# A change to a kernel

A Trainium2 kernel in raw Bass. Each change is traced through the code before it is run; then its result is given, and at the end why.

## The inputs

From the reference program:

~~~python
D_MODEL = 1024
BATCH = 1
SEQ = 256
DEPTH = 2
DEC_BATCH = 8
DEC_SEQ = 8
PAST_LEN = 2048
PAGE_SIZE = 128
A_HEADS = 8
A_HEAD = 64
A_WIDTH = A_HEADS * A_HEAD
LORA_W = 64
LORA_A = 64
LORA_G = 160
SHIFT_W = 3 * A_WIDTH + LORA_W + LORA_A + LORA_G
A_SPLITS = [A_WIDTH, 2 * A_WIDTH, 3 * A_WIDTH, 3 * A_WIDTH + LORA_W, 3 * A_WIDTH + LORA_W + LORA_A]
GN_EPS_A = 64e-5
B_HEADS = 8
B_DK = 64
B_DV = 128
B_QK = B_HEADS * B_DK
B_V = B_HEADS * B_DV
RET_W = 2 * B_QK + 2 * B_V
RET_CHUNK = 128
ROPE_BASE = 10000.0
GN_EPS_B = 1e-5
IN_W = SHIFT_W + RET_W + 2 * D_MODEL
D_FF = -(-8 * D_MODEL // (3 * 256)) * 256
RMS_EPS = 1e-6
kernel_name = 'hybrid_rwkv7_retention_decoder'
_drawn_inputs = setup_inputs
def setup_inputs(seed: int = 0) -> dict:
    key = jax.random.key(seed)
    ks = jax.random.split(key, 32)
    f32 = jnp.float32
    nrm = lambda k, shape, s: jax.random.normal(k, shape, f32) * s
    gain = lambda k, shape: 1.0 + 0.05 * jax.random.normal(k, shape, f32)
    return {
        'x_prompt': nrm(ks[0], (BATCH, SEQ, D_MODEL), 1.0),
        'x_sample': nrm(ks[1], (DEC_BATCH, DEC_SEQ, D_MODEL), 1.0),
        'state_wkv': nrm(ks[2], (DEPTH, DEC_BATCH, A_HEADS, A_HEAD, A_HEAD), 0.1),
        'state_ret': nrm(ks[3], (DEPTH, DEC_BATCH, B_HEADS, B_DK, B_DV), 0.1),
        'state_shift': nrm(ks[4], (DEPTH, DEC_BATCH, SHIFT_W), 1.0),
        'norm_mix_pre': gain(ks[5], (DEPTH, D_MODEL)),
        'w_in': nrm(ks[6], (DEPTH, D_MODEL, IN_W), D_MODEL ** -0.5),
        'mu_shift': jax.random.uniform(ks[7], (DEPTH, SHIFT_W), f32),
        'w0': jax.random.uniform(ks[8], (DEPTH, A_WIDTH), f32, -6.0, 0.0),
        'lora_w_up': nrm(ks[9], (DEPTH, LORA_W, A_WIDTH), 0.5 * LORA_W ** -0.5),
        'a0': nrm(ks[10], (DEPTH, A_WIDTH), 0.3),
        'lora_a_up': nrm(ks[11], (DEPTH, LORA_A, A_WIDTH), 0.5 * LORA_A ** -0.5),
        'lora_g_up': nrm(ks[12], (DEPTH, LORA_G, A_WIDTH), LORA_G ** -0.5),
        'k_k': 0.85 + 0.02 * jax.random.normal(ks[13], (DEPTH, A_WIDTH), f32),
        'k_a': gain(ks[14], (DEPTH, A_WIDTH)),
        'r_k': nrm(ks[15], (DEPTH, A_HEADS, A_HEAD), 0.1),
        'gn_a_gain': gain(ks[16], (DEPTH, A_WIDTH)),
        'gn_a_bias': nrm(ks[17], (DEPTH, A_WIDTH), 0.02),
        'w_out_a': nrm(ks[18], (DEPTH, A_WIDTH, D_MODEL), A_WIDTH ** -0.5),
        'gn_b_gain': gain(ks[19], (DEPTH, B_V)),
        'gn_b_bias': nrm(ks[20], (DEPTH, B_V), 0.02),
        'w_out_b': nrm(ks[21], (DEPTH, B_V, D_MODEL), B_V ** -0.5),
        'w_o': nrm(ks[22], (DEPTH, D_MODEL, D_MODEL), D_MODEL ** -0.5),
        'norm_mix_post': gain(ks[23], (DEPTH, D_MODEL)),
        'norm_ffn_pre': gain(ks[24], (DEPTH, D_MODEL)),
        'w_ffn_gate': nrm(ks[25], (DEPTH, D_MODEL, D_FF), D_MODEL ** -0.5),
        'w_ffn_up': nrm(ks[26], (DEPTH, D_MODEL, D_FF), D_MODEL ** -0.5),
        'w_ffn_down': nrm(ks[27], (DEPTH, D_FF, D_MODEL), D_FF ** -0.5),
        'norm_ffn_post': gain(ks[28], (DEPTH, D_MODEL)),
    }
def setup_inputs(seed=0):
    import zlib
    import numpy as np
    out = dict(_drawn_inputs(seed))
    spreads = {}
    factors = {'gn_a_bias': 3.285, 'gn_b_bias': 2.971}
    for name, (base, spread) in spreads.items():
        noise = np.random.default_rng([zlib.crc32(name.encode()), seed]).standard_normal(out[name].shape)
        drawn = base * np.exp(spread * noise) if base else spread * noise
        out[name] = __import__('jax').numpy.asarray(drawn.astype(out[name].dtype))
    for name, factor in factors.items():
        out[name] = (out[name] * factor).astype(out[name].dtype)
    return out
~~~

## The kernel

This version passes the check below. Parts that the changes do not touch are left out, as marked.

~~~python
import numpy as np
import concourse.bass as bass
from concourse import mybir
from concourse.alu_op_type import AluOpType as ALU
from contextlib import ExitStack
DEPTH, D, KT = 2, 1024, 8
TP, NSEQ, SEQ_S = 256, 8, 8
TS = NSEQ * SEQ_S
T = TP + TS
HP, C = 4, 64
NST = HP + 1
NCHUNK = TP // C
# ... lines 13 to 19 left out
T_WOA, T_WOB, T_WO, T_GU, T_DOWN, NT = 55, 59, 67, 75, 119, 141
G_WOA, G_WOB, G_WO, G_GU, G_DOWN, NG = 55, 63, 71, 79, 123, 131
RING, EARLY, OPEN = 3, 6, 5
# ... lines 23 to 40 left out
M_X1T, M_X1, M_STRT, M_STR, M_INC, M_LT, M_LOW, M_RST = 0, 64, 128, 256, 384, 512, 576, 832
NMK = M_RST + T
R_D, R_DS, R_DQ, R_DK, R_KE, R_QX, NRC = 0, 2048, 2304, 2816, 2832, 2864, 2928
GAMMA8 = [float((1.0 - 2.0 ** (-5.0 - h)) ** 8) for h in range(8)]
LORA = (0, 4, 1, 5, 2, 6, 3, 7, 8, 9, 10, 11)
ZPLAN = [("za", j) for j in range(6)] + [("act", 0)] + [("za", j) for j in (6, 7)] + [("lora", i) for i in range(4)] + [("za", 8)] \
    + [("lora", i) for i in range(4, 8)] + [("za", 9), ("kk", 0)] + [("lora", i) for i in range(8, 12)] \
# ... lines 48 to 75 stand in the diff
V_AT, A_AT, P_AT = ({op: i + 1 for i, op in enumerate(ops)} for ops in (V_OPS, A_OPS, P_OPS))
SEQ = [("w", 0), ("u", 0), ("ys", 0), ("w", 1), ("u", 1), ("as0", SAMPLE), ("ys", 1), ("w", 2), ("as1", SAMPLE), ("u", 2),
       ("as2", SAMPLE), ("ys", 2), ("as3", SAMPLE), ("w", 3), ("w", SAMPLE), ("u", 3), ("u", SAMPLE), ("ys", 3), ("y", SAMPLE),
       ("s0", SAMPLE), ("s1", SAMPLE), ("s2", SAMPLE), ("s3", SAMPLE)]
V_FIRST = max(j for j, _ in PIECE_AT.values()) + 1
FILL_AFTER = {("w", 0): [("turn", 0)], ("u", 0): [("turn", 1)], ("ys", 0): [("tile", 4)], ("w", 1): [("turn", 2)],
              ("u", 1): [("turn", 3)], ("ys", 1): [("tile", 5)], ("w", 2): [("turn", 4)], ("ys", 2): [("tile", 6)],
              ("as3", SAMPLE): [("turn", 5)], ("w", 3): [("tile", 7)], ("w", SAMPLE): [("turn", 6)], ("u", 3): [("turn", 7)]}
# ... lines 84 to 90 left out
TAIL_USES = [n for n in TAIL if n[0] not in ("s", "gate")]
# ... lines 92 to 109 left out
def program(nc, x_t, wts, pvec, lora, shift0, fixed, rmask, trig, rconst, wkv_st, ret_d, ret_t,
# ... lines 111 to 115 left out
    with ctx:
# ... lines 117 to 121 left out
        def at(name, kb, cols, dt=F32):
            assert kb * KB + cols * 4 <= 126 * KB
            return nc.alloc_sbuf_tensor_at(name, [128, cols], dt, offset=int(arena_base + kb * KB))
# ... lines 125 to 139 left out
        sig, cs, p_in, p_prev, p_inv, a_gate, kk, tmp4 = (at(n, 5 * i, 4 * T) for i, n in enumerate(
            ("sig", "cs", "p_in", "p_prev", "p_inv", "a_gate", "kk", "tmp4")))
        xt, makt, e_sq, m_sq = (at(n, 5 * i, 1280) for i, n in enumerate(("xt", "makt", "e_sq", "m_sq")))
        x_sq, v_st = at("x_sq", 113.75, 1280), at("v_st", 119, 1280)
# ... lines 144 to 158 stand in the diff
        asr = at("asr", 36, 512)
        p_sq = [at("p_sq0", 40, 1280), at("p_sq1", 45, 1280)]
# ... lines 161 to 167 stand in the diff
        cos_sin = at("cos_sin", 113.75, 2 * T)
        rot_tmp = at("rot_tmp", 116.25, T)
        v_tok = at("v_tok", 38, 2560)
        retp = [at("retp", 36, 384), at("retp_last", 123.5, 128)]
# ... lines 172 to 192 left out
        core = [ctx.enter_context(nc.psum_tensor(f"core{i}", [128, 512], F32)) for i in range(5)]
# ... lines 194 to 196 left out
        def bank(g):
# ... lines 198 to 208 left out
        def many(n, *names, unit=1):
            return [Signal(name, n, unit) for name in names]
# ... lines 211 to 243 left out
        ret_upd_evac, = many(2 * HP, "ret_upd_evac")
        state_begun, = many(1, "state_begun")
        lora_done, lora_evac = many(12, "lora_done", "lora_evac")
        kk_sum, kk_max, bonus_sum, mean_a, cent_a, squared_a, var_a, log_a = many(
# ... lines 248 to 254 stand in the diff
        round_p, = many(len(P_OPS), "round_p")
        old_decayed, = many(HP, "old_decayed")
        aside_done, aside_evac = many(len(ASIDE), "aside_done", "aside_evac")
        seq_done, = many(len(SEQ), "seq_done")
# ... lines 259 to 297 left out
        def c4(t):
            return t[:, 0:4 * T].rearrange("p (c t) -> p c t", c=4)
        def ch(t, c, lo=0, hi=T):
            return t[:, c * T + lo:c * T + hi]
        def stream(t, s):
            if s < HP:
                return t[:, s * T:s * T + TP].rearrange("p (m t) -> p m t", m=4)
            return c4(t)[:, :, TP:T]
        def pairs(t, s, w):
            return t[:, s * 4 * w:(s + 1) * 4 * w].rearrange("p (m c) -> p m c", m=4)
        def step_mats(t, c, w):
# ... lines 309 to 314 stand in the diff
            return t.rearrange("p m (a c) -> p m a c", a=2)[:, :, i, :]
        def gate_of(j):
            return ch((s_gate, s_ga, s_gb)[(j - T_GATE) // 8], (j - T_GATE) % 8)
# ... lines 318 to 323 left out
        def bc(ap, axis, n):
            shape = list(ap.shape)
            return ap.unsqueeze(axis).broadcast_to(shape[:axis] + [n] + shape[axis:])
        ident, blk, pick, ones = (fx[:, o:o + 128] for o in (F_ID, F_BLK, F_PICK, F_ONES))
        i2 = fx[:, F_I2:F_I2 + C]
# ... lines 329 to 335 left out
        def kind(s, o):
            return o + C * (s == HP)
        def made(layer, op):
            if op in V_AT:
                return round_v(layer, V_AT[op])
            return round_a(layer, A_AT[op])
        def emptied(layer, job):
            name, lv, s = job
# ... lines 344 to 347 left out
        def round_bank(job):
            return banks[(JOB_AT[job] - 1) % ROUND_BANKS]
        block = ctx.enter_context(nc.Block())
        @block.sync
        def _(sp):
# ... lines 353 to 361 left out
            def swaps(layer):
                sp.wait_ge(*round_v(layer, len(V_OPS)))
                sp.wait_ge(*round_p(layer, len(P_OPS)))
                sp.dma_start(cos_sin[:, :], trig).then_inc(trig_loaded.sem, 16)
                for i in range(4):
                    to, of = 32 * i, 32 * (i ^ 1)
                    sp.dma_start(qk_rot[to:to + 32, :], qk_raw[of:of + 32, :]).then_inc(qk_swapped.sem, 16)
# ... lines 369 to 377 left out
        def _(pool):
            def plus_one(t, s):
                return pool.tensor_tensor(pairs(t, s, C), pairs(t, s, C), bc(i2, 1, 4), ALU.add)
            def by_seq(t):
                return t.rearrange("p m (s t) -> p m s t", s=NSEQ)
            pool.memset(h_hi[:, 8 * T:].bitcast(F32), 0.0).then_inc(pad_ready, 1)
# ... lines 384 to 389 stand in the diff
                        pool.wait_ge(*made(layer, op))
                        plus_one(xt, s).then_inc(round_p.sem, 1)
                    elif name == "x":
# ... lines 393 to 399 stand in the diff
                    elif name == "p":
                        pool.wait_ge(*made(layer, ("m", 0, s)))
                        if lv >= 3:
                            pool.wait_ge(*round_done(layer, JOB_AT["e", lv - 2, s]))
                        pool.tensor_tensor(pairs(p_sq[lv % 2], s, C), pairs(m_sq, s, C), mask(M_LOW + C * (lv - 1)), ALU.mult)\
                            .then_inc(round_p.sem, 1)
# ... lines 406 to 413 stand in the diff
                    steps[0] += 1
                    ins.then_inc(pool_step.sem, 1)
                def rotate(i):
                    if i in (0, HP):
                        both = cos_sin[:, :].rearrange("p (a t) -> p a t", a=2)
                        link(pool.tensor_tensor(both, both, bc(root[:, :], 1, 2), ALU.mult))
# ... lines 420 to 423 left out
                    pool.tensor_tensor(ch(qk_rot, i), ch(qk_rot, i), rot_tmp[:, :], ALU.add).then_inc(rotated.sem, 1)
# ... lines 425 to 430 left out
                pool.wait_ge(*seq_done(layer, SEQ_AT["as3", SAMPLE]))
                for h in range(HP):
                    s3 = s0_st[:, h * 512:(h + 1) * 512].rearrange("p (s c) -> p s c", s=NSEQ)
                    pool.tensor_tensor(s3, s3, bc(seq_decay[:, h * NSEQ:(h + 1) * NSEQ], 2, C), ALU.mult).then_inc(old_decayed.sem, 1)
                for i in range(6, 8):
                    rotate(i)
                for i in range(HP):
                    pool.wait_ge(*squared_a(layer, i + 1))
                    pool.tensor_tensor(ch(y_a, i), ch(y_a, i), ch(g_a, i), ALU.mult).then_inc(y_gated.sem, 1)
                for hp in range(HP):
                    pool.wait_ge(*v_summed(layer, hp + 1))
                    if hp == 0:
                        pool.wait_ge(*seq_done(layer, SEQ_AT["s3", SAMPLE]))
# ... lines 444 to 448 left out
                    pool.tensor_tensor(v_cent[hp % 2][:, 512:640].rearrange("p (a d) -> p a d", a=1),
                                       v_sample(hp).rearrange("p (a d) -> p a d", a=1), bc(sums[:, 4:5], 2, 128), ALU.add).then_inc(v_centred.sem, 1)
                assert steps[0] == POOL_STEPS, steps
        @block.scalar
        def _(act):
            act.dma_start(pv[:, :].rearrange("p (d n) -> p d n", d=DEPTH), pvec.rearrange("d p n -> p d n")).then_inc(vec_loaded, 16)
            act.dma_start(fx[:, :], fixed).then_inc(fixed_loaded, 16)
            def load_consts(layer):
                act.dma_start(lora_w[:, :], lora[layer]).then_inc(lora_loaded.sem, 16)
                act.dma_start(shift_in[:, :], shift0[layer]).then_inc(shift_loaded.sem, 16)
                act.dma_start(mk[:, :], rmask).then_inc(mask_loaded.sem, 16)
# ... lines 460 to 465 left out
            made = [0]
            def high_all(upto):
                while made[0] <= min(upto, DEPTH * NT - 1):
# ... lines 469 to 472 left out
                    act.activation(w_hi[n % RING][:, :], w_raw[n % RING][:, :], ACT.Copy).then_inc(hi_ready.sem, 1)
                    made[0] += 1
            def open_x(layer, k, gain, ready):
                for c in range(KT):
                    ready(c)
                    act.activation(ch(h_hi, c), ch(x, c), ACT.Copy, scale=vec_of(layer)(gain, c)).then_inc(h_high.sem, 1)
# ... lines 479 to 489 left out
            for layer in range(DEPTH):
# ... lines 491 to 505 left out
                def x_root(k):
                    act.wait_ge(*x_partial(layer, k))
                    act.activation(acc[:, :], core[0][:, 0:T], ACT.Copy).then_inc(x_parted.sem, 1)
# ... lines 509 to 522 left out
                def lora_out(n):
                    i = LORA[n]
                    act.wait_ge(*lora_done(layer, n + 1))
                    ps = core[n % 5][:, 0:T]
# ... lines 527 to 532 left out
                    ins.then_inc(lora_evac.sem, 1)
                def keys(_):
                    act.wait_ge(*zs_ready(layer, 7))
                    for i in range(HP):
                        act.activation(ch(kk, i), ch(zs, 3 + i), ACT.Copy, scale=vec("k_k", i)).then_inc(kk_made.sem, 1)
                    act.wait_ge(*kk_made(layer, HP))
                    act.activation(tmp4[:, :], kk[:, :], ACT.Square).then_inc(kk_sq.sem, 1)
# ... lines 540 to 542 left out
                def qk(j):
                    act.wait_ge(*finished(layer, j))
                    high(j + RING)
                    act.activation(ch(qk_raw, j - T_QK), bank(j)[:, 0:T], ACT.Copy).then_inc(dense_evac_a.sem, 1)
# ... lines 547 to 559 left out
                act.wait_ge(*b_ready(layer, 1))
                act.dma_start(s0_st[:, :], wkv_st[layer]).then_inc(s0st_loaded.sem, 16)
                def values(j):
# ... lines 563 to 567 left out
                    act.activation(v_f[(j - T_V) % len(v_f)][:, :], bank(j)[:, 0:T], ACT.Copy).then_inc(v_feat.sem, 1)
                for i, slot in enumerate(ROUNDS, 1):
                    for job in map(named, slot.split()):
                        if not on_act(job):
                            continue
                        name, lv, s = job
# ... lines 574 to 581 stand in the diff
                        act.activation(to, round_bank(job)[:, 0:256].rearrange("p (m c) -> p m c", m=4), ACT.Copy).then_inc(round_a.sem, 1)
                    if i in PIECE_AT and PIECE_AT[i][1][1] == KT:
                        values(T_V + PIECE_AT[i][0])
                def turned_values(h):
                    act.wait_ge(*v_turned(layer, h + 1))
                    vt = v_tok[:, 0:2048].rearrange("p (b c) -> p b c", b=2)
                    act.activation(vt[:, :, h * 128:(h + 1) * 128], core[4][:, 0:256].rearrange("p (b c) -> p b c", b=2), ACT.Copy)
                    own = slice(C * (h % 2), C * (h % 2) + C)
                    act.activation(v_sample(h // 2)[own], core[4][own, 256:384], ACT.Copy).then_inc(v_tok_ready.sem, 1)
                def aside(name, c):
                    act.wait_ge(*aside_done(layer, ASIDE_AT[name, c]))
                    b, o = seq_place(name, c)
                    ps = banks[b][:, o:o + 256].rearrange("p (m c) -> p m c", m=4)
# ... lines 595 to 602 left out
                    act.activation(to, ps, ACT.Copy).then_inc(aside_evac.sem, 1)
# ... lines 604 to 617 left out
                act.wait_ge(*seq_evac(layer, EVAC_AT["u", SAMPLE]))
# ... lines 619 to 621 left out
                act.dma_start(wkv_p[layer], s_st[:, :]).then_inc(wkvp_stored.sem, 16)
                act.wait_ge(*seq_evac(layer, EVAC_AT["y", SAMPLE]))
# ... lines 624 to 632 left out
                for what, i in TAIL:
# ... lines 634 to 638 left out
                    elif what == "mean":
                        act.wait_ge(*cent_a(layer, i + 1))
                        act.activation(ch(sq_a, i), ch(y_a, i), ACT.Square).then_inc(squared_a.sem, 1)
# ... lines 642 to 649 left out
                act.activation(sq_a[:, :], sq_a[:, :], ACT.Exp, scale=-0.5).then_inc(root_a.sem, 1)
                act.wait_ge(*seq_evac(layer, EVAC_AT["s3", SAMPLE]))
# ... lines 652 to 694 left out
                for i in range(8):
                    if i % 2 == 0:
                        act.wait_ge(*yb_done(layer, i // 2 + 1))
                    act.activation(ch(h_hi, i), o_of(i), ACT.Copy).then_inc(yb_high.sem, 1)
                    high(T_WOA + 2 + i // 2)
                high(T_WO + 2 - 1)
                def project_out(before, after, group0, gain, k):
                    for c in range(8):
# ... lines 703 to 705 left out
                        act.activation(ch(sq8_mixed if k == 1 else sq8, c), bank(g)[:, 0:T], ACT.Square).then_inc(y_squared.sem, 1)
                        act.activation(ch(y_out, c), bank(g)[:, 0:T], ACT.Copy, scale=vec(gain, c)).then_inc(dense_evac_a.sem, 1)
# ... lines 708 to 742 left out
        def _(dve):
# ... lines 744 to 760 left out
            for layer in range(DEPTH):
                vec = vec_of(layer)
                steps = [0]
                def link(ins):
                    steps[0] += 1
                    ins.then_inc(dve_step.sem, 1)
                    dve.wait_ge(*dve_step(layer, steps[0]))
# ... lines 768 to 776 left out
                def norm_add(k, added, lows, after=None):
# ... lines 778 to 793 left out
                    for i, (lo, hi) in enumerate(X_GROUPS):
# ... lines 795 to 797 left out
                        dve.tensor_tensor(xs, xs, y, ALU.add).then_inc(added.sem, 1)
# ... lines 799 to 815 left out
                def shifted(j):
# ... lines 817 to 819 left out
                    dve.tensor_tensor(z[:, 1 + TP:ZW].rearrange("p (s t) -> p s t", s=NSEQ)[:, :, 1:],
                        *(t[:, TP:T].rearrange("p (s t) -> p s t", s=NSEQ) for t in (bank(j), root)), ALU.mult).then_inc(dense_evac_v.sem, 1)
# ... lines 822 to 828 left out
                    dve.scalar_tensor_tensor(ch(zs, j, TP, T).rearrange("p (s t) -> p s t", s=NSEQ), seqs(diff), vec("mu", j), seqs(z),
                        ALU.mult, ALU.add).then_inc(zs_ready.sem, 1)
# ... lines 831 to 836 left out
                dve.wait_ge(*lora_evac(layer, 8))
# ... lines 838 to 851 left out
                zk, zr, zv = (zs[:, o * T:(o + 4) * T] for o in (3, 7, 11))
                dve.wait_ge(*kk_sq(layer, 1))
                dve.wait_ge(*lora_evac(layer, 8))
# ... lines 855 to 858 left out
                for i in range(HP):
                    dve.scalar_tensor_tensor(ch(bonus, i), ch(zr, i), vec("r_k", i), ch(zk, i), ALU.mult, ALU.mult).then_inc(bonus_in.sem, 1)
                    dve.wait_ge(*bonus_in(layer, i + 1))
                dve.wait_ge(*exp_ready(layer, 1))
                pi4, pp4, pn4 = c4(p_in), c4(p_prev), c4(p_inv)
                link(dve.tensor_copy(chunk_decay[:, :].rearrange("p (h m) -> p h m", h=HP), pi4[:, :, C - 1:TP:C]))
                link(dve.tensor_copy(seq_decay[:, :].rearrange("p (h s) -> p h s", h=HP), pi4[:, :, TP + SEQ_S - 1:T:SEQ_S]))
                def both(out_of, a, b, last=True):
                    for lo, hi, s0, s1 in ((0, TP, 0, HP), (TP, T, HP, NST)):
                        u, v = (t[:, :, lo:hi].rearrange("p h (m c) -> p h m c", c=C) for t in (a, b))
                        ins = dve.tensor_tensor(out_of(s0, s1), u, v, ALU.mult)
# ... lines 870 to 884 stand in the diff
                for i in range(HP):
                    dve.wait_ge(*bonus_sum(layer, i + 1))
                    dve.tensor_tensor(ch(bonus, i), core[i][:, 0:T], ch(zv, i), ALU.mult).then_inc(bonus_out.sem, 1)
# ... lines 888 to 897 stand in the diff
                        low(layer, T_V + LOW_AT[i])
                    if on_act(job):
                        continue
                    name, lv, s = job
# ... lines 902 to 913 stand in the diff
                            masked(m_sq, p64, kind(s, M_STR))
                    elif name == "e":
                        masked(e_sq, p64, M_LT)
                    else:
                        t = pairs(xt if name == "dt" else x_sq, s, C)
                        dve.tensor_tensor(t, t, p64, ALU.subtract).then_inc(round_v.sem, 1)
                dve.wait_ge(*round_v(layer, len(V_OPS)))
# ... lines 921 to 934 left out
                def after_step(step):
# ... lines 936 to 938 left out
                    if name == "w":
                        if c == 0:
                            dve.tensor_copy(h4(w), pv64("w'", c)).then_inc(seq_evac.sem, 1)
                        else:
                            dve.wait_ge(*aside_evac(layer, ASIDE_AT["w'", c]))
                            dve.tensor_tensor(h4(w), pv64("w", c), h4(w_vs if c == SAMPLE else w_v), ALU.add).then_inc(seq_evac.sem, 1)
                    elif name == "u":
                        dve.tensor_scalar(h4(u), pv64("u", c), -1.0, None, ALU.mult).then_inc(seq_evac.sem, 1)
                        if c == SAMPLE:
                            dve.wait_ge(*seq_evac(layer, EVAC_AT["u", SAMPLE]))
                    elif name == "ys":
# ... lines 950 to 955 left out
                        else:
                            link(dve.tensor_tensor(h4(s_st), pv64("s", c), h4(s_v), ALU.add))
                        dve.tensor_tensor(h4(s_st), h4(s_st), decay, ALU.mult).then_inc(seq_evac.sem, 1)
                        y = c4(y_a)[:, :, c * C:(c + 1) * C]
                        dve.tensor_tensor(y, y, pv64("y", c), ALU.add).then_inc(seq_evac.sem, 1)
                    elif name == "as3":
                        dve.tensor_copy(asr[:, :], core[2][:, :]).then_inc(seq_evac.sem, 1)
                        for h in range(2):
                            spread(h, v_exp, pairs(v_st, HP, C)[:, h, :])
# ... lines 965 to 971 stand in the diff
                        st = s0_st[:, h * 512:(h + 1) * 512]
                        dve.wait_ge(*old_decayed(layer, h + 1))
                        for q in range(2):
                            part = st[:, 256 * q:256 * q + 256]
                            link(dve.tensor_tensor(part, part, of_v[q][:, 0:256], ALU.add))
                            ins = dve.tensor_tensor(part, part, of_u[q][:, 0:256], ALU.add)
# ... lines 978 to 981 left out
                def gate_bonus(i):
                    dve.scalar_tensor_tensor(ch(bonus, i), ch(bonus, i), vec("gna_b", i), ch(g_a, i), ALU.add, ALU.mult).then_inc(bonus_gated.sem, 1)
# ... lines 984 to 989 left out
                def gate(j):
                    dve.wait_ge(*finished(layer, j))
                    dve.tensor_tensor(gate_of(j), bank(j)[:, 0:T], root[:, :], ALU.mult).then_inc(dense_evac_v.sem, 1)
                def make_qexp(hp):
                    dve.wait_ge(*rotated(layer, hp + 1))
                    q4 = bc(ch(qk_rot, hp, TP, T).rearrange("p (j t) -> p j t", j=4), 2, 4)
                    m4 = bc(rc_small[:, R_QX - R_DQ:NRC - R_DQ].rearrange("p (a t) -> p a t", a=4), 1, 4)
                    dve.tensor_tensor(q_exp[:, :].rearrange("p (j a t) -> p j a t", j=4, a=4), q4, m4, ALU.mult).then_inc(qexp_ready.sem, 1)
                    dve.wait_ge(*qexp_ready(layer, hp + 1))
                for what, i in TAIL_V:
# ... lines 1000 to 1005 left out
                    elif what == "mean":
                        ps = core[TAIL_USES.index((what, i)) % 2][:, 0:T]
                        dve.wait_ge(*mean_a(layer, i + 1))
                        dve.scalar_tensor_tensor(ch(y_a, i), ps, -1.0 / C, ch(y_a, i), ALU.mult, ALU.add).then_inc(cent_a.sem, 1)
# ... lines 1010 to 1028 left out
                def finish_ya(i):
# ... lines 1030 to 1036 left out
                    split(ch(ya_hi, i), ch(ya_lo, i), ch(y_a, i)).then_inc(ya_ready.sem, 1)
# ... lines 1038 to 1116 left out
                for g in range(G_WOA, G_WOB):
                    dve.wait_ge(*finished(layer, g))
                    t = ch(s_ga, g - G_WOA)
                    dve.tensor_tensor(t, bank(g)[:, 0:T], t, ALU.mult).then_inc(dense_evac_v.sem, 1)
# ... lines 1121 to 1132 left out
                for c in range(8):
                    g = G_WOB + c
                    dve.wait_ge(*finished(layer, g))
                    dve.tensor_tensor(tmp1[:, :], bank(g)[:, 0:T], ch(s_gb, c), ALU.mult).then_inc(dense_evac_v.sem, 1)
# ... lines 1137 to 1147 left out
                for q in range(FK // 2):
                    g = G_GU + 4 * q
                    for i, t in ((0, silu_g[0]), (2, silu_g[1]), (1, up_g[0]), (3, up_g[1])):
                        dve.wait_ge(*finished(layer, g + i))
                        dve.tensor_tensor(t[:, :], bank(g + i)[:, 0:T], root[:, :], ALU.mult).then_inc(dense_evac_v.sem, 1)
# ... lines 1153 to 1163 left out
                made = [T_DOWN + EARLY]
# ... lines 1165 to 1172 left out
        def _(pe):
            pe.wait_ge(fixed_loaded, 16)
            pe.wait_ge(pad_ready, 2)
            for layer in range(DEPTH):
                def mm(out, lhsT, rhs, start=True, stop=True):
                    return pe.matmul(out, lhsT, rhs, start=start, stop=stop)
                def open_bank(g):
# ... lines 1180 to 1185 left out
                    elif g == T_GATE + 6:
                        pe.wait_ge(*seq_evac(layer, EVAC_AT["s3", SAMPLE]))
# ... lines 1188 to 1218 left out
                def x_sum(k, half):
                    pe.wait_ge(*x_squared(layer, (k - 1) * KT + 4 * half + 4))
# ... lines 1221 to 1228 left out
                def opening(j0, g0, high, ready, first, order):
                    for k, i, *rest in order:
# ... lines 1231 to 1237 left out
                        whole, lo, both = bank(g)[:, 0:T], rest == ["low"], rest == []
# ... lines 1239 to 1254 left out
                def lora_mm(n):
# ... lines 1256 to 1259 left out
                    if n >= 5:
                        pe.wait_ge(*lora_evac(layer, n - 4))
                    ps, c = core[n % 5][:, 0:T], (i % 4) * 128
# ... lines 1263 to 1274 left out
                for what, i in ZPLAN:
# ... lines 1276 to 1280 left out
                    elif what == "sum":
                        pe.wait_ge(*kk_sq(layer, 1))
                        pe.wait_ge(*lora_evac(layer, 12))
# ... lines 1284 to 1293 left out
                def halves(out, lhsT, rhs, start=True, stop=True):
                    mm(out[0:C], lhsT[0:C], rhs[0:C], start, stop)
                    return mm(out[C:2 * C], lhsT[C:2 * C], rhs[C:2 * C], start, stop)
                def across(out, lhsT, rhs, start=True, stop=True):
                    mm(out[C:2 * C], lhsT[0:C], rhs[0:C], start, stop)
                    return mm(out[0:C], lhsT[C:2 * C], rhs[C:2 * C], start, stop)
                waited = {}
                def need(signal):
                    sem, value = signal
                    if waited.get(sem.name, -1) < value:
                        pe.wait_ge(sem, value)
                        waited[sem.name] = value
                def operands(job):
                    name, lv, s = job
                    if name == "e":
                        need(masked_by_pool(layer, "p", lv, s) if lv else made(layer, ("m", 0, s)))
                        need(made(layer, ("dt", lv - 1, s)) if lv else masked_by_pool(layer, "xt", 0, s))
                    elif name in ("dt", "d"):
                        need(made(layer, ("e", lv, s)))
                        need(made(layer, ("d", lv - 1, s)) if lv else masked_by_pool(layer, "x", 0, s))
                    elif name in ("tk", "tb") and s == HP:
# ... lines 1315 to 1320 stand in the diff
                    b128 = slice((4 * s + m) * 128, (4 * s + m + 1) * 128)
                    b64 = slice((4 * s + m) * C, (4 * s + m + 1) * C)
                    of = slice(m * C, (m + 1) * C)
                    ps, ps64 = bank[:, m * 128:(m + 1) * 128], bank[:, of]
# ... lines 1325 to 1340 stand in the diff
                        return turned(ps64, x_sq[:, b64], e_sq[:, b64])
                    return halves(ps64, e_sq[:, b64], x_sq[:, b64])
                pe.wait_ge(*bonus_out(layer, HP))
                for i, slot in enumerate(ROUNDS, 1):
                    pair = [named(t) for t in slot.split()]
                    for job in pair:
                        n = JOB_AT[job] - 1
                        if n >= ROUND_BANKS:
                            need(emptied(layer, JOBS[n - ROUND_BANKS]))
                        elif n == len(core):
                            pe.wait_ge(*evacuated_by(layer, T_V - 1))
# ... lines 1352 to 1359 stand in the diff
                def turn(h):
                    pe.wait_ge(*v_feat(layer, h + 1))
                    if h:
# ... lines 1363 to 1384 left out
                for name, c in SEQ:
                    w, u = (wu_s, wu_s) if c == SAMPLE else (w_st, u_st)
                    def mat(t, h, w):
                        return step_mats(t, c, w)[:, h, :]
                    def out(what, h):
                        b, o = seq_place(what, c)
                        return banks[b][:, o + h * C:o + (h + 1) * C]
                    def col(t, h):
                        return t[:, h * C:(h + 1) * C]
                    def beside(h):
                        for what, cc in BESIDE.get((name, c), []):
                            b, o = seq_place(what, cc)
                            ps = banks[b][:, o + h * C:o + (h + 1) * C]
# ... lines 1398 to 1401 left out
                            else:
                                ins = across(ps, step_mats(tok, cc, 128)[:, h, 0:C], step_mats(v_st, cc, C)[:, h, :])
# ... lines 1404 to 1407 left out
                        if first > 1:
                            pe.wait_ge(*aside_evac(layer, first - 1))
                    if name in ("as0", "as1", "as2", "as3"):
# ... lines 1411 to 1417 stand in the diff
                            if s % 2 == 0:
                                beside(s // 2)
                            ins = halves(o3[:, :, toks], col(s0_st, h * NSEQ + s), a3[:, :, toks])
                        done(ins)
                    elif name == "w":
                        if c == SAMPLE:
                            evac("as3", c)
                            pe.wait_ge(*aside_evac(layer, ASIDE_AT["y'", SAMPLE]))
                        elif c:
                            evac("ys", c - 1)
# ... lines 1428 to 1436 stand in the diff
                    elif name == "u":
                        evac("w", c)
                        for h in range(HP):
                            beside(h)
                            ins = halves(out("u", h), mat(xt, h, C), col(w, h))
                        done(ins)
                    elif name in ("ys", "y"):
                        evac("u", c)
# ... lines 1445 to 1451 stand in the diff
                            for h in range(HP):
                                ins = halves(out("s", h), mat(tok, h, 128)[:, C:2 * C], col(u, h))
                        done(ins)
# ... lines 1455 to 1459 left out
                def sample_state(h):
# ... lines 1461 to 1466 left out
                    tk = step_mats(tok, SAMPLE, 128)[:, h, :]
# ... lines 1468 to 1473 left out
                for what, i in TAIL:
# ... lines 1475 to 1484 left out
                    ps = core[use % 2][:, 0:T]
                    if what == "mean":
                        if i == 0:
                            evac("y", SAMPLE)
                        mm(ps, blk, ch(y_a, i)).then_inc(mean_a.sem, 1)
                    else:
                        pe.wait_ge(*squared_a(layer, i + 1))
                        mm(ps, blk, ch(sq_a, i)).then_inc(var_a.sem, 1)
# ... lines 1493 to 1519 left out
                for hp in range(HP):
# ... lines 1521 to 1538 left out
                    for u in range(2):
                        for j in range(4):
                            of = slice((2 * j + u) * 128, (2 * j + u + 1) * 128)
# ... lines 1542 to 1552 left out
                    for par in range(2):
                        ps, s2 = core[3 + par], st[:, par * 384:(par + 1) * 384]
                        mm(ps[:, 0:TP], vc[par], s2[:, 0:TP], True, False)
                        mm(ps[:, 128:TP], vc[2 + par], s2[:, TP:384], False, True)
                    both = core[3][:, TP:TP + 2 * TS]
                    mm(both, vc[4], sts[:, :], True, False)
                    mm(both, cross[:, :], rc_small[:, hp * 128:(hp + 1) * 128], False, True).then_inc(mixed.sem, 1)
# ... lines 1560 to 1615 left out
def constants():
# ... lines 1617 to 1641 left out
    for lv in range(1, 5):
# ... lines 1643 to 1662 left out
    j, of, tok = p // 32, p % 32 // 16, p // 32 * 16 + p % 16
# ... lines 1664 to 1673 left out
def layout(v):
# ... lines 1675 to 1701 left out
    last = lg[:, 128:].reshape(DEPTH, 32, 4, 128).transpose(0, 2, 1, 3).reshape(DEPTH, 128, 128)
# ... lines 1703 to 1739 left out
~~~

## The check

Each version is built for the chip and then run in the instruction-level simulator with its race detector on. The run must end, and the outputs must be finite and agree with the reference within bounds. A version can fail by a data race, a semaphore race, a deadlock, NaN or inf, wrong values, a read of memory that it has not written, or a refusal by the build. The simulator fills memory that was never written with NaN and refuses most reads of bytes that still belong to an earlier tile.

## Change 1, to the kernel above

~~~diff
--- before.py
+++ after.py
@@ -48,28 +48,27 @@
     + [("za", j) for j in range(10, 13)] + [("sum", 0)] + [("za", 13), ("za", 14)]
 SAMPLE = NCHUNK
 FLIP = (1, 2, 3)
-ROUNDS = ("vt0", "mt0 mx1", "mt1 mx2", "mt2 mx3", "mt3 kt0", "m0 kt1", "m1 kt2", "m2 kt3", "m3 e01", "mt4 e02", "e00 e03",
-          "m4 kt4", "tb0 dt01", "d01 tk0", "dt00 dt02", "d00 dt03", "d02 e11", "d03 tk1", "e10 e12", "e04 dt11", "dt10 e13",
-          "d10 dt12", "d11 tk2", "d12 dt13", "d13 e21", "e20 e22", "dt04 tk3", "d04 e23", "dt20 dt21", "d20 dt22", "d21 dt23",
-          "d22 tk4", "d23 e31", "e30 e32", "e14 vt1", "dt30 e33", "d30 dt31", "d31 dt32", "d32 dt33", "d33 vt2", "e40 e41",
-          "dt14 e42", "tb1 vt3", "dt40 e43", "tb2 dt41", "tb3 dt42", "tb4 vt4", "dt43")
+ROUNDS = ("vt0 vt4", "ma1 mx1", "mb1 mx2", "ma2 mx3", "mb2 ka0", "ma3 kb0", "mb3 ka1", "m1 kb1", "m2 ka2", "ma0 kb2", "mb0 ka3",
+          "m3 kb3", "m0 e01", "mt4 e02", "m4 e03", "e00 dt01", "d01 dt02", "d02 dt03", "dt00 e11", "d03 e12", "d00 e13", "e04 kt4",
+          "e10 dt11", "d11 dt12", "d12 dt13", "dt04 tk4", "dt10 e21", "d13 e22", "d10 e23", "d04 vt1", "e20 dt21", "d21 dt22", "d22 dt23",
+          "e14 vt2", "dt20 e31", "d23 e32", "d20 e33", "e30 dt31", "d31 dt32", "d32 dt33", "dt30 e41", "d33 e42", "d30 e43", "e40 dt41",
+          "dt14 dt42", "tb4 dt43", "dt40 vt3")
 THIRDS = ((0, 3), (3, 6), (6, 8))
-PIECE_AT = {at: (n // 3, THIRDS[n % 3]) for n, at in enumerate((2, 5, 8, 12, 16, 20, 24, 28, 32, 37, 42, 48))}
-LOW_AT = {10: 1, 18: 2, 30: 3, 42: 4}
+PIECE_AT = {at: (n // 3, THIRDS[n % 3]) for n, at in enumerate((4, 8, 12, 15, 19, 22, 26, 29, 33, 37, 40, 44))}
+LOW_AT = {12: 1, 20: 2, 31: 3, 42: 4}
 ROUND_BANKS = 6
-MASKS = ("xt0", "x1", "xt1", "x2", "xt2", "x3", "xt3", "x0", "p10", "p20", "p11", "p21", "p12", "p22", "p13", "p23", "xt4", "x4",
-         "p14", "k4", "b4", "kt0", "kt1", "p31", "p30", "p32", "p33", "kt2", "p41", "p40", "p42",
-         "p43", "kt3", "kt4")
+MASKS = ("x1", "xt1", "x2", "xt2", "x3", "xt3", "xt0", "p11", "p12", "x0", "p13", "xt4", "p10", "x4", "k4", "p21", "p22", "p23",
+         "p20", "p14", "b4", "kt0", "kt1", "p31", "p32", "p33", "p30", "kt2", "p41", "p42", "p43", "p40", "kt3", "kt4")
 def named(text):
     name = text.rstrip("0123456789")
     ns = [int(t) for t in text[len(name):]]
     return name, ns[0] if len(ns) == 2 else 0, ns[-1]
 def on_act(job):
     name, lv, s = job
-    return name in ("vt", "kt", "tk", "tb") or (name == "e" and lv > 0) or (name == "m" and s in FLIP)
+    return name in ("vt", "kt", "ka", "kb", "tk", "tb") or (name == "e" and lv > 0) or (name == "m" and s in FLIP)
 JOBS = [named(t) for slot in ROUNDS for t in slot.split()]
 JOB_AT = {j: i + 1 for i, j in enumerate(JOBS)}
-PARTS = {"mt": ("xt", "mrb"), "m": ("x", "m"), "mx": ("x",)}
+PARTS = {"mt": ("xt", "mrb"), "ma": ("xt_a", "mrb_a", "tok_a"), "mb": ("xt", "mrb", "tok_b"), "m": ("x", "m"), "mx": ("x",)}
 V_OPS = [(part, lv, s) for name, lv, s in JOBS if not on_act((name, lv, s)) for part in PARTS.get(name, (name,))]
 A_OPS = [j for j in JOBS if on_act(j)]
 P_OPS = [named(t) for t in MASKS]
@@ -144,15 +143,17 @@
         zpad = at("zpad", 40, ZA * ZW)
         tok = at("tok", 50, 2560)
         lora_w = at("lora_w", 60, 1152)
-        ar = at("ar", 60, 2560)
-        b_st, k_st = at("b_st", 70, 1280), at("k_st", 75, 1280)
+        rb = at("rb", 60, 2560)
+        a_st, k_st = at("a_st", 70, 1280), at("k_st", 75, 1280)
+        eye = at("eye", 80, C)
+        rai = at("rai", 60, 7680)
         zs = at("zs", 80, ZA * T)
         mrb, mrk = at("mrb", 83.75, 1280), at("mrk", 88.75, 1280)
         diff = at("diff", 104, ZW)
         g_a, bonus = at("g_a", 99, 1280), at("bonus", 104, 1280)
         shift_in = at("shift_in", 125, ZA * NSEQ)
         mk = at("mk", 109, NMK)
-        w_st, u_st, s_st = at("w_st", 80, 256), at("u_st", 81, 256), at("s_st", 82, 256)
+        w_st, u_st, s_st = at("w_st", 80.25, 256), at("u_st", 81.25, 256), at("s_st", 82.25, 256)
         s0_st = at("s0_st", 24, 2048)
         v_f = [at("v_f0", 32, T), at("v_f1", 33.25, T), at("v_f2", 34.5, T), at("v_f3", 48, T)]
         wu_s = at("wu_s", 98, 256)
@@ -161,7 +162,7 @@
         k_dec, b_dec = at("k_dec", 36, 256), at("b_dec", 37, 256)
         w_v, s_v, w_vs = (at(n, kb, 256) for n, kb in (("w_v", 94), ("s_v", 95), ("w_vs", 96)))
         v_exp, u_exp = [at("v_exp0", 20, 256), at("v_exp1", 21, 256)], [at("u_exp0", 22, 256), at("u_exp1", 23, 256)]
-        y_a, sq_a = at("y_a", 70, 1280), at("sq_a", 75, 1280)
+        y_a, sq_a = at("y_a", 75, 1280), at("sq_a", 70, 1280)
         ret0 = [at("ret0_first", 0, 1024), at("ret0_rest", 20, 3072)]
         rc_small = at("rc_small", 4, NRC - R_DQ)
         qk_rot = at("qk_rot", 10, 8 * T)
@@ -248,7 +249,7 @@
             HP, "kk_sum", "kk_max", "bonus_sum", "mean_a", "cent_a", "squared_a", "var_a", "log_a")
         kk_root, root_a = many(1, "kk_root", "root_a")
         kk_made, bonus_gated, y_gated = many(HP, "kk_made", "bonus_gated", "y_gated")
-        k_ready, b_ready = many(1, "k_ready", "b_ready")
+        k_ready, b_ready, eye_ready = many(1, "k_ready", "b_ready", "eye_ready")
         round_done, = many(len(JOBS), "round_done")
         round_v, = many(len(V_OPS), "round_v")
         round_a, = many(len(A_OPS), "round_a")
@@ -309,6 +310,12 @@
             if c == SAMPLE:
                 return pairs(t, HP, w)
             return t[:, 0:HP * 4 * w].rearrange("p (s m c) -> p s m c", s=HP, m=4)[:, :, c, :]
+        def two(t, s, half, w):
+            return t[:, (4 * s + 2 * half) * w:(4 * s + 2 * half + 2) * w].rearrange("p (m c) -> p m c", m=2)
+        def row(s, m, n):
+            j = 4 * s + m
+            d = 2560 - C * j
+            return rai[:, 2 * C * j:2 * C * j + n * d].rearrange("p (x d) -> p x d", x=n)[:, :, 0:C]
         def h4(t, w=C):
             return t[:, 0:4 * w].rearrange("p (m c) -> p m c", m=4)
         def ar_of(t, i):
@@ -384,6 +391,8 @@
             pool.memset(h_lo[:, 8 * T:].bitcast(F32), 0.0).then_inc(pad_ready, 1)
             pool.wait_ge(fixed_loaded, 16)
             for layer in range(DEPTH):
+                pool.wait_ge(*lora_evac(layer, len(LORA)))
+                pool.tensor_copy(eye[:, :], i2).then_inc(eye_ready.sem, 1)
                 for op in P_OPS:
                     name, lv, s = op
                     if name == "xt":
@@ -393,7 +402,7 @@
                         pool.wait_ge(*made(layer, op))
                         plus_one(x_sq, s).then_inc(round_p.sem, 1)
                     elif name == "kt":
-                        pool.wait_ge(*made(layer, op))
+                        pool.wait_ge(*made(layer, op if s == HP else ("kb", 0, s)))
                         for t, o in ((makt, M_STRT), (mrk, M_INC)):
                             ins = pool.tensor_tensor(pairs(t, s, C), pairs(t, s, C), mask(kind(s, o)), ALU.mult)
                         ins.then_inc(round_p.sem, 1)
@@ -406,8 +415,8 @@
                     else:
                         if name == "k":
                             pool.wait_ge(*b_ready(layer, 1))
-                        t, dec = (k_st, k_dec) if name == "k" else (b_st, b_dec)
-                        pool.tensor_tensor(by_seq(h4(dec)), by_seq(pairs(t, s, C)),
+                        of, dec = (pairs(k_st, s, C), k_dec) if name == "k" else (ar_of(pairs(rb, s, 128), 1), b_dec)
+                        pool.tensor_tensor(by_seq(h4(dec)), by_seq(of),
                                            bc(seq_decay[:, :].rearrange("p (h s) -> p h s", h=HP), 3, SEQ_S), ALU.mult).then_inc(round_p.sem, 1)
                 steps = [0]
                 def link(ins):
@@ -574,8 +583,14 @@
                         act.wait_ge(*round_done(layer, JOB_AT[job]))
                         if name == "kt":
                             p128 = round_bank(job)[:, :].rearrange("p (m c) -> p m c", m=4)
-                            act.activation(pairs(makt, s, C), ar_of(p128, 0), ACT.Copy)
-                            act.activation(pairs(mrk, s, C), ar_of(p128, 1), ACT.Copy).then_inc(round_a.sem, 1)
+                            act.activation(pairs(mrk, s, C), ar_of(p128, 0), ACT.Copy)
+                            act.activation(pairs(makt, s, C), ar_of(p128, 1), ACT.Copy).then_inc(round_a.sem, 1)
+                            continue
+                        if name in ("ka", "kb"):
+                            p192, half = round_bank(job)[:, 0:384].rearrange("p (m x c) -> p m x c", m=2, x=3), name == "kb"
+                            act.activation(two(mrk, s, half, C), p192[:, :, 0, :], ACT.Copy)
+                            act.activation(two(makt, s, half, C), p192[:, :, 1, :], ACT.Copy)
+                            act.activation(two(tok, s, half, 128)[:, :, 0:C], p192[:, :, 2, :], ACT.Copy).then_inc(round_a.sem, 1)
                             continue
                         to = {"vt": pairs(v_st, s, C), "m": pairs(m_sq, s, C), "e": pairs(e_sq, s, C),
                               "tk": pairs(tok, s, 128)[:, :, 0:C], "tb": pairs(tok, s, 128)[:, :, C:2 * C]}[name]
@@ -870,15 +885,15 @@
                         if s0 == 0 or last:
                             link(ins)
                     return ins
-                def in_ar(i):
+                def in_rb(i):
                     def out(s0, s1):
-                        t = ar[:, s0 * 512:s1 * 512].rearrange("p (h m a c) -> p h m a c", a=2, c=C, m=4 if s0 == 0 else 1)
+                        t = rb[:, s0 * 512:s1 * 512].rearrange("p (h m a c) -> p h m a c", a=2, c=C, m=4 if s0 == 0 else 1)
                         return t[:, :, :, i, :]
                     return out
                 def in_st(t):
                     return lambda s0, s1: t[:, s0 * 256:s1 * 256].rearrange("p (h m c) -> p h m c", c=C, m=4 if s0 == 0 else 1)
                 low(layer, T_QK + 4)
-                both(in_ar(1), c4(zr), pi4)
+                both(in_rb(0), c4(zr), pi4)
                 low(layer, T_QK + 5)
                 both(in_st(k_st), c4(zk), pn4, last=False).then_inc(k_ready.sem, 1)
                 low(layer, T_QK + 6)
@@ -888,10 +903,10 @@
                 dve.wait_ge(*kk_root(layer, 1))
                 link(dve.scalar_tensor_tensor(kk[:, :], kk[:, :], KK_SCALE ** 0.5, tmp4[:, :], ALU.mult, ALU.mult))
                 low(layer, T_QK + 7)
-                both(in_ar(0), c4(kk), pp4)
+                both(in_st(a_st), c4(kk), pp4)
                 low(layer, T_V)
                 link(dve.tensor_tensor(a_gate[:, :], kk[:, :], a_gate[:, :], ALU.mult))
-                both(in_st(b_st), c4(a_gate), pn4, last=False).then_inc(b_ready.sem, 1)
+                both(in_rb(1), c4(a_gate), pn4, last=False).then_inc(b_ready.sem, 1)
                 dve.wait_ge(*b_ready(layer, 1))
                 for i, job in ((i, named(t)) for i, slot in enumerate(ROUNDS, 1) for t in slot.split()):
                     if i in LOW_AT and named(ROUNDS[i - 1].split()[0]) == job:
@@ -902,12 +917,17 @@
                     dve.wait_ge(*round_done(layer, JOB_AT[job]))
                     p128 = round_bank(job)[:, :].rearrange("p (m c) -> p m c", m=4)
                     p64 = round_bank(job)[:, 0:256].rearrange("p (m c) -> p m c", m=4)
-                    a_part, r_part = ar_of(p128, 0), ar_of(p128, 1)
+                    p192 = round_bank(job)[:, 0:384].rearrange("p (m x c) -> p m x c", m=2, x=3)
                     def masked(dst, src, m):
                         return dve.tensor_tensor(pairs(dst, s, C), src, mask(m), ALU.mult).then_inc(round_v.sem, 1)
                     if name == "mt":
-                        masked(xt, a_part, M_X1T)
-                        masked(mrb, r_part, kind(s, M_INC))
+                        masked(xt, ar_of(p128, 1), M_X1T)
+                        masked(mrb, ar_of(p128, 0), kind(s, M_INC))
+                    elif name in ("ma", "mb"):
+                        half = name == "mb"
+                        for t, x_, o in ((xt, 1, M_X1T), (mrb, 0, M_INC)):
+                            dve.tensor_tensor(two(t, s, half, C), p192[:, :, x_, :], bc(mk[:, o:o + C], 1, 2), ALU.mult).then_inc(round_v.sem, 1)
+                        dve.tensor_copy(two(tok, s, half, 128)[:, :, C:2 * C], p192[:, :, 2, :]).then_inc(round_v.sem, 1)
                     elif name in ("m", "mx"):
                         masked(x_sq, p64, M_X1)
                         if name == "m":
@@ -965,7 +985,7 @@
                     elif name == "y":
                         y = c4(y_a)[:, :, TP:T]
                         dve.wait_ge(*aside_evac(layer, ASIDE_AT["y'", c]))
-                        link(dve.tensor_tensor(y, y, ar_of(h4(asr, 128), 1), ALU.add))
+                        link(dve.tensor_tensor(y, y, ar_of(h4(asr, 128), 0), ALU.add))
                         dve.tensor_tensor(y, y, pv64("y", c), ALU.add).then_inc(seq_evac.sem, 1)
                     elif name in ("s0", "s1", "s2", "s3"):
                         h = int(name[1])
@@ -1315,6 +1335,8 @@
                         need(masked_by_pool(layer, "k" if name == "tk" else "b", 0, s))
                     elif name != "vt":
                         need(b_ready(layer, 1))
+                        if name in ("ma", "mb", "ka", "kb"):
+                            need(eye_ready(layer, 1))
                 def product(job, m):
                     name, lv, s = job
                     bank = round_bank(job)
@@ -1325,16 +1347,19 @@
                     turned = across if s in FLIP else halves
                     if name == "vt":
                         return across(ps64, stream(zs[:, 11 * T:15 * T], s)[:, m, :], i2)
-                    if name == "mt":
-                        return halves(ps, b_st[:, b64], ar[:, b128])
-                    if name == "kt":
-                        return across(ps, k_st[:, b64], ar[:, b128])
+                    b_of = rb[:, b128][:, C:2 * C]
+                    if name in ("ma", "mb", "ka", "kb"):
+                        ps192 = bank[:, m % 2 * 192:(m % 2 + 1) * 192].rearrange("p (x c) -> p x c", x=3)
+                        return halves(ps192, b_of, row(s, m, 3)) if name[0] == "m" else across(ps192, k_st[:, b64], row(s, m, 3))
+                    if name in ("mt", "kt"):
+                        ps128 = ps.rearrange("p (x c) -> p x c", x=2)
+                        return halves(ps128, b_of, row(s, m, 2)) if name == "mt" else across(ps128, k_st[:, b64], row(s, m, 2))
                     if name == "tk":
-                        return across(ps64, k_dec[:, of] if s == HP else k_st[:, b64], i2)
+                        return across(ps64, k_dec[:, of], i2)
                     if name == "tb":
-                        return halves(ps64, b_dec[:, of] if s == HP else b_st[:, b64], i2)
+                        return halves(ps64, b_dec[:, of], i2)
                     if name in ("m", "mx"):
-                        return (across if name == "mx" else halves)(ps64, ar[:, b128][:, 0:C], b_st[:, b64])
+                        return (across if name == "mx" else halves)(ps64, a_st[:, b64], b_of)
                     if name == "e":
                         return turned(ps64, (p_sq[lv % 2] if lv else m_sq)[:, b64], xt[:, b64])
                     if name == "dt":
@@ -1352,8 +1377,11 @@
                         operands(job)
                     for m in range(4):
                         for job in pair:
-                            ins = product(job, m)
-                            if m == 3:
+                            half = job[0] in ("ma", "mb", "ka", "kb")
+                            if half and m >= 2:
+                                continue
+                            ins = product(job, m + 2 * (job[0] in ("mb", "kb")))
+                            if m == (1 if half else 3):
                                 ins.then_inc(round_done.sem, 1)
                     if i in PIECE_AT:
                         piece(T_V + PIECE_AT[i][0], *PIECE_AT[i][1])
@@ -1411,7 +1439,7 @@
                         h = int(name[2])
                         if h == 0:
                             pe.wait_ge(*s0st_loaded(layer, 1))
-                        a3 = mat(ar, h, 128).rearrange("p (a t) -> p a t", a=2)
+                        a3 = row(SAMPLE, h, 2)
                         o3 = core[2][:, h * 128:(h + 1) * 128].rearrange("p (a t) -> p a t", a=2)
                         for s in range(NSEQ):
                             toks = slice(s * SEQ_S, (s + 1) * SEQ_S)
@@ -1428,9 +1456,9 @@
                         for h in range(HP):
                             beside(h)
                             if c == SAMPLE:
-                                ins = halves(out("w", h), asr[:, h * 128:h * 128 + C], i2)
+                                ins = halves(out("w", h), asr[:, h * 128 + C:h * 128 + 2 * C], i2)
                             elif c:
-                                ins = halves(out("w", h), mat(ar, h, 128)[:, 0:C], col(s_st, h))
+                                ins = halves(out("w", h), mat(a_st, h, C), col(s_st, h))
                             else:
                                 ins = across(out("w'", h), mat(makt, h, C), mat(v_st, h, C))
                         done(ins)
@@ -1445,7 +1473,7 @@
                         for h in range(HP):
                             state = c not in (0, SAMPLE)
                             if state:
-                                halves(out("y", h), col(s_st, h), mat(ar, h, 128)[:, C:2 * C], True, False)
+                                halves(out("y", h), col(s_st, h), mat(rb, h, 128)[:, 0:C], True, False)
                             beside(h)
                             ins = halves(out("y", h), col(u, h), mat(mrb, h, C), not state, True)
                         if name == "ys":
~~~

### Trace

1. Hunks in order.
 - Schedule: new `ROUNDS`, `PIECE_AT`, `LOW_AT` and `MASKS`. Jobs `ma`/`mb`/`ka`/`kb` each cover half of the four m, and `PARTS` gains `xt_a`, `mrb_a`, `tok_a`, `tok_b`.
 - Arena: `ar` becomes `rb` (60 KB) and `b_st` becomes `a_st` (70). `eye` is at 80, alias `rai` at 60 with 7680 columns. `w_st`/`u_st`/`s_st` shift by 0.25 KB, and `y_a`/`sq_a` swap.
 - Semaphore `eye_ready`; helpers `two` and `row`.
 - Pool writes `eye`, and its kt wait and the `b` decay source change.
 - ACT evacuates kt/ka/kb.
 - DVE fills `rb` and `a_st`, and evacuates ma/mb.
 - The sample's `y` step on DVE uses part 0 of `asr`.
 - PE needs `eye_ready`, has new products, and increments `round_done` at m=1 for half jobs.
 - The sequence steps read `a_st`, `rb` and `row`.

2. Does `row` address the right bytes? With j=4s+m and d=2560-64j, the three blocks start at 128j, 128j+d = 2560+64j, and 128j+2d = 5120.
 - j=0: 0, 2560, 5120. j=7: 896, 3008, 5120. j=19: 2432, 3776, 5120.
 - These are the r half of `rb`, block j of `a_st` (70 KB is column 2560), and `eye` (80 KB is column 5120).
 - The slice ends at 7680-64j, inside 7680. For n=2 it ends at 5120.
 The addressing is right.

3. Is `eye` safely written? It spans 80 to 80.25 KB, over the first bytes of `zs`. `pool.wait_ge(*lora_evac(layer, len(LORA)))` waits for all 12 lora evacuations, which follow the lora matmuls. Later steps use `zs` from chunk 3 (83.75 KB) on, and the moved `w_st`, `u_st`, `s_st` end at 83.25. PE takes `need(eye_ready(layer, 1))` before any 3-block product. The source `i2` follows `pool.wait_ge(fixed_loaded, 16)`, and Pool touches only SBUF. This closes on the printed lines.

4. Are the new PE operands legal? Output is `bank[:, m % 2 * 192:...]`, 192 columns; with m=0,1 or (after +2) 2,3 it covers columns 0 to 383 of a 512-column bank. The moving operand is 3 strided blocks of 64, with dim 0 still the partition. The Trainium skill's PSUM page limits one matmul's output to one bank, and this fits. Contents: block 0 is r against b (or k), block 1 is a, block 2 the identity. That gives the transposes that `tok` receives in `tok[...,0:C]` (ka/kb) and `tok[...,C:2*C]` (ma/mb). Evacuations read `p192[:, :, 0..2, :]` consistently.

5. Does the swap of `y_a` and `sq_a` hit live data? `a_st` at 70 is now read in steps `w`, so `y_a` goes to 75 over `k_st`. The last visible reads of `k_st` are ka/kb/kt products and Pool's `k`, all before the sequence. `sq_a` over `a_st` is written only in the tail, after `cent_a`. Other users of 70 to 80 KB would be in left-out arena lines, so nothing is concluded from them.

6. Do Pool's waits find their keys? `xt` comes from the `mb` part, after `ma` did `xt_a` on the same DVE queue; `x1` comes from `mx1` in round 2; kt for s<4 waits on `("kb", 0, s)`, an A_OP following `ka` on ACT. MASKS starts `x1 xt1 x2 xt2`, matching mx1, mb1, mx2, mb2. No cycle is visible there.

7. Does `round_done` still count jobs in JOBS order? Consumers wait `round_done(layer, JOB_AT[job])`, a count, so the n-th increment must belong to job n. PE's loop:
 `if half and m >= 2: continue`
 `if m == (1 if half else 3): ins.then_inc(round_done.sem, 1)`
 Numbering: vt0 1, vt4 2, ma1 3, mx1 4, mb1 5, mx2 6, ma2 7, mx3 8, mb2 9, ka0 10, ma3 11, kb0 12, mb3 13, ka1 14, m1 15, kb1 16.
 - Round 2, `ma1 mx1`: ma1 increments at m=1 (3), mx1 at m=3 (4). In order.
 - Round 5, `mb2 ka0`: both at m=1, in pair order (9, 10). In order.
 - Round 8, `m1 kb1`: m1 is full and stands first, kb1 is half and second. At m=1, kb1 increments, so the count becomes 15. Then PE issues m1's products for m=2 and m=3, and only the last raises it to 16.
 Thus count 15, the value assigned to m1, is reached by kb1's completion while half of m1 is outstanding.

8. Who consumes m1? `on_act` gives `name == "m" and s in FLIP`, so ACT. Its wait is `act.wait_ge(*round_done(layer, JOB_AT[job]))`, value 15 within the layer. It then copies `round_bank(job)[:, 0:256]`, all four m, into `m_sq`. Job 15 uses bank (15-1)%6 = 2. PE's remaining four matmuls (two halves each for m=2 and m=3) write columns 128 to 255 of that bank.

9. Does something else order ACT after them? ACT's preceding job is ka1 (count 14), whose wait is lower. The ACT lines from the wait to the copy are printed and hold no other wait. PE issues m=2 and 3 immediately after the increment, with no wait on ACT in between. Program order on PE only puts those matmuls after the increment, which is the wrong side. So ACT's read and PE's writes of bank 2 are unordered; the Trainium skill's PSUM page counts an engine read beside a TensorE write in one bank and quadrant as a collision.

10. Other pairs of this form: `m2 ka2` (round 9) and `m3 kb3` (round 12) also put a full job first and a half job second. The early count is met the same way, and the consumer is again ACT. `ma0 kb2` and `mb0 ka3` are half with half and are in order.

11. Could it surface as something else first? Columns 128 to 255 of bank 2 were already written by mb2 (job 9), so the early read is of finite stale data, neither NaN nor unwritten memory. All `round_done` increments come from the one PE queue in a fixed order, so the semaphore itself is not raced. Wrong values in `m_sq` would be a consequence, after the unordered access. Steps 2 to 6 showed no build refusal or cycle. The forecast is a data race in layer 0, round 8, between ACT's copy of m1 and PE's last m1 matmuls.

Verdict before the run: it fails with a data race (chance of passing: 4 in 100).

### Result

The version read memory that it had not written, or went out of bounds.

~~~text
RuntimeError: Attempt to read data for sbuf tensor rai_71 (id: 50) accessed memory that's potentially conflicting with
  - rb_67 (line 123, 
~~~

## Trying a fix

The message, cut after `line 123,`, refuses a read through `rai_71` over bytes that belong to `rb_67`; line 123 is the allocation in `at`. DVE writes r and b through `rb` and a through `a_st`, Pool writes `eye`, and nothing writes through `rai`. Yet `row` reads `rai` at 128j, 2560+64j and 5120, first in `ma1` of round 2. Step 2 proved the addresses and missed the owner. The line `rai = at("rai", 60, 7680)` set this off. Writes and reads must share one tensor, so `rb`, `a_st`, `k_st` and `eye` become slices of `rai`; `k_st` joins because it lies inside the span of a three-block row. Steps 7 to 10 hold as a second fault behind it: `kb1`, `ka2` and `kb3` increment before the full job listed first. Half jobs moved to m=2 and m=3 restore job order.

~~~diff
--- before.py
+++ after.py
@@ -144,8 +144,6 @@
         tok = at("tok", 50, 2560)
         lora_w = at("lora_w", 60, 1152)
-        rb = at("rb", 60, 2560)
-        a_st, k_st = at("a_st", 70, 1280), at("k_st", 75, 1280)
-        eye = at("eye", 80, C)
         rai = at("rai", 60, 7680)
+        rb, a_st, k_st, eye = (rai[:, lo:hi] for lo, hi in ((0, 2560), (2560, 3840), (3840, 5120), (5120, 5120 + C)))
         zs = at("zs", 80, ZA * T)
         mrb, mrk = at("mrb", 83.75, 1280), at("mrk", 88.75, 1280)
@@ -1379,8 +1377,8 @@
                         for job in pair:
                             half = job[0] in ("ma", "mb", "ka", "kb")
-                            if half and m >= 2:
+                            if half and m < 2:
                                 continue
-                            ins = product(job, m + 2 * (job[0] in ("mb", "kb")))
-                            if m == (1 if half else 3):
+                            ins = product(job, m - 2 * (job[0] in ("ma", "ka")))
+                            if m == 3:
                                 ins.then_inc(round_done.sem, 1)
                     if i in PIECE_AT:
~~~

Every byte that `row` reads is now last written through `rai`, at unchanged addresses, and all jobs increment at m=3 in pair order, so count 15 again means `m1`. New risk: `rai` reaches to 90 KB over `zs` and `mrb`, harmless if ownership follows the written bytes, as the other overlapping tiles suggest. The early `vt4` and the moved `y_a` rest partly on left-out lines and could still show a race. A pass is likelier than not. Chance of passing: 77 in 100.

The patched version passed the check.

The run confirms that the patched version, not run on a chip, passes; neither hunk ran alone. The slices move no byte and add no wait: that hunk only quiets the check. `if m == 3:` puts `round_done` back in job order and cures the race, though no run reported it. Half jobs now interleave with m=2 and m=3 of a full partner, no longer with m=0 and m=1. No printed `row` block reads `k_st`, so its slice is not shown to be needed.

## Why change 1 failed

The check refuses most reads of bytes that still belong to an earlier tile. The message names `rb`, through which DVE had written bytes that `row` reads through `rai`. Before the change, `ar` was written and read under one name. For this fault only the checker objects: addresses agree, and PE waits on `b_ready` and `eye_ready`.

A wait for count n covers job n only if job n is complete at the n-th increment, which increments in job order ensure. One increment per job at m=3, in pair order, kept that before.

The trace in hindsight. Step 2 stopped short: its arithmetic holds, but it closed with "The addressing is right." and did not ask under which name the bytes were written. The check's own text refuses a read of bytes that still belong to an earlier tile, and the first read through `row`, in round 2, precedes round 8, where the trace put the failure. Step 3 says that it "closes on the printed lines", but the lines that read the first chunk of `zs`, which `eye` overwrites, are left out.

Steps 7 to 10 described a real fault that the failing run did not reach. The patched version does not have it, since a half job now runs at m=2 and m=3 and cannot finish before a full job listed first.

Step 11 looked back only for "build refusal or cycle" and so missed the earlier refusal of a read; its forecast of a data race as the outcome was false. Its other remark, that the early read would find finite data from `mb2`, holds: job 9 uses bank (9-1)%6 = 2, columns 0 to 383.

To carry over. When a change adds a second allocation over bytes that other named tensors fill, check under which name each byte was last written before it is read, as well as whether the addresses agree.
